# A change to a kernel

A Trainium2 kernel in raw Bass. Each change is traced through the code before it is run; then its result is given, and at the end why.

## The inputs

From the reference program:

~~~python
D_MODEL = 1024
BATCH = 1
SEQ = 256
DEPTH = 1
CHUNK = 64
D_POOL = D_MODEL // 2
POOL_WINDOWS = (2, 4, 8, 16)
POOL_GROUPS = len(POOL_WINDOWS)
POOL_GROUP_DIM = D_POOL // POOL_GROUPS
D_CONV = D_MODEL // 2
CONV_WIDTH = 3
D_IN = D_POOL + 3 * D_CONV + 2 * D_MODEL
N_KEYS = 128
N_EXPERTS = N_KEYS * N_KEYS
PEER_HEADS = 8
PEER_QUERY_DIM = 256
PEER_HALF = PEER_QUERY_DIM // 2
PEER_TOPK = 16
PEER_TOKEN_BLOCK = 128
RMS_EPS = 1e-6
DEPTH_2 = 2
N_A_LAYERS = DEPTH_2 // 2
N_B_LAYERS = DEPTH_2 - N_A_LAYERS
MEM_LEN = 256
MEM_HEADS = 4
MEM_HEAD_DIM = 64
MEM_W = MEM_HEADS * MEM_HEAD_DIM
MIX_W = D_MODEL
MAIN_W = MIX_W - MEM_W
GLA_HEADS = 4
GLA_DV = MAIN_W // GLA_HEADS
GLA_DK = GLA_DV // 2
GLA_RANK = 16
GLA_GATE_NORM = 16.0
GLA_CHUNK = 16
NSA_HEADS = 12
NSA_GROUPS = 4
NSA_HEAD_DIM = MAIN_W // NSA_HEADS
NSA_REP = NSA_HEADS // NSA_GROUPS
CMP_BLOCK = 32
CMP_STRIDE = 16
CMP_HIDDEN = 128
SEL_BLOCK = 64
SEL_TOPK = 16
WINDOW = 512
Q_BLOCK = 64
REL_BUCKETS = 32
def setup_inputs(seed=0):
    out = dict(first_inputs(seed))
    for name, value in second_inputs(seed + 1).items():
        if name != "x":
            out[name + "_2"] = value
    return out
def setup_inputs(seed=0):
    import zlib
    import numpy as np
    out = dict(_drawn_inputs(seed))
    spreads = {}
    factors = {'pool_scale': 3.101,
     'norm_mix_2': 5.157,
     'norm_mem_2': 8.0,
     'norm_ffn_2': 4.96,
     'conv_b_2': 8.0,
     'gla_b_gate_2': 8.0,
     'gla_out_norm_2': 8.0,
     'kv_norm_2': 8.0,
     'cmp_pos_2': 20.031,
     'cmp_b1_2': 200.0,
     'cmp_b2_2': 200.0,
     'final_norm_2': 22.917,
     'rel_bias_2': 3.903}
    for name, (base, spread) in spreads.items():
        noise = np.random.default_rng([zlib.crc32(name.encode()), seed]).standard_normal(out[name].shape)
        drawn = base * np.exp(spread * noise) if base else spread * noise
        out[name] = jnp.asarray(drawn.astype(out[name].dtype))
    for name, factor in factors.items():
        out[name] = (out[name] * factor).astype(out[name].dtype)
    return out
~~~

## The kernel

This version passes the check below. Parts that the changes do not touch are left out, as marked.

~~~python
import concourse.bass as bass
from concourse import mybir
from contextlib import ExitStack
S = 256
D = 1024
KT = D // 128
TT = S // 128
HEADS, TOPK, NKEYS = 8, 16, 128
UNITS = TT * HEADS
NBUF = 8
DEEP = 4
PAIRS = TOPK // 2
# ... lines 13 to 17 left out
GH, DK, DV = 4, 96, 192
# ... lines 19 to 21 left out
ACT_, DVE_ = "act", "dve"
# ... lines 23 to 29 left out
for _name, _c, _w in STREAM:
    SLOT0[_name] = _n
    _n += _c
GROUPS = [("mean_x", 1, DVE_), ("wina", 4, ACT_), ("mean_mem", 1, DVE_), ("win", 12, ACT_), ("bias", 2, ACT_), ("poolmap", 2, ACT_), ("mix", 8, DVE_),
# ... lines 34 to 41 stand in the diff
          ("mean_f0", 1, DVE_), ("ffn0", PLAIN, DVE_), ("mean_kv", 1, DVE_), ("kvc", 2, ACT_), ("nsamq", 1, ACT_), ("nsagl", 1, ACT_),
          ("cmp_hid", 1, ACT_), ("nsaq0", 1, ACT_), ("cmp_out", 1, DVE_), ("nsaq1", 1, ACT_), ("nsaq2", 1, ACT_),
          ("kvs0", 1, ACT_), ("cmp_s", 1, DVE_), ("kvs1", 1, ACT_), ("kvs2", 1, ACT_), ("cmp_pT", 1, ACT_), ("kvs3", 1, ACT_),
          ("wout1", 4, DVE_), ("mean_f1", 1, DVE_), ("ffn1", PLAIN, DVE_), ("mean_out", 1, DVE_)]
GROUP0, TAKER, TAKEN = {}, [], []
for _name, _c, _e in GROUPS:
    GROUP0[_name] = len(TAKER)
# ... lines 49 to 56 left out
        elif _name in ("wqa", "wqb", "wqc", "wqd", "wout", "wout0", "wout1", "memkv", "kvc", "nsamq", "nsagl"):
            USED.append(("group", GROUP0[_name] + _s + 1))
        elif _name in ("nsaq", "kvs"):
# ... lines 60 to 68 left out
        elif _name in ("glalr", "glamq"):
# ... lines 70 to 94 left out
class Steps:
    def __init__(self, eng, sem):
        self.eng, self.sem, self.n, self.at = eng, sem, 0, None
    def __call__(self, ins):
        ins.then_inc(self.sem, 1)
        self.n += 1
    def join(self):
        self.eng.wait_ge(self.sem, self.n if self.at is None else self.at + (self.n - self.n0))
# ... lines 103 to 109 left out
def program(nc, a, out):
# ... lines 111 to 114 left out
    with ctx:
        def sb(name, shape, dt=f32):
            return ctx.enter_context(nc.sbuf_tensor(name, shape, dt))
        def sem(name):
            return ctx.enter_context(nc.semaphore(name))
        wring = sb("wring", [128, RING, SLOT])
        xT = sb("xT", [128, KT, S])
        hT = sb("hT", [128, KT, S])
        cst = sb("cst", [128, CST_W])
        prm = sb("prm", [128, PRM_W])
        memk = sb("memk", [128, 2, 2, S])
        memv = sb("memv", [128, 2, TT, 256])
# ... lines 127 to 132 stand in the diff
        def phase(at=0):
            free["at"] = at
        def take(*shape, rows=128):
# ... lines 136 to 149 left out
        def C(name, w, rows=128):
            return cst[0:rows, CST[name]:CST[name] + w]
        def P(name, i=0, w=1, rows=128):
            return prm[0:rows, PRM[name] + i:PRM[name] + i + w]
        ident = C("ident", 128)
# ... lines 155 to 157 left out
        memn = [take(KT, S), take(KT, S)]
# ... lines 159 to 176 left out
        diag = take(4, 2, 128)
# ... lines 178 to 193 left out
        gate = take(DEEP, 16)
        dot = take(DEEP, 16)
        act2 = take(2, 2)
# ... lines 197 to 202 stand in the diff
        gk = take(GH, S, rows=DK)
        gg = take(2 * GH, S, rows=DK)
        gmq = take(2, S)
        glr = take(S, rows=16)
# ... lines 207 to 225 left out
        sqF = take(KT, S)
# ... lines 227 to 241 left out
        sqE = take(KT, S)
# ... lines 243 to 279 left out
        bank = [ctx.enter_context(nc.psum_tensor(f"bank{b}", [128, 512], f32)) for b in range(4)]
        wide = ctx.enter_context(nc.psum_tensor("wide", [128, 4, 512], f32))
        x_in = [sem("x_in0"), sem("x_in1")]
        prm_in = sem("prm_in")
        loaded = sem("loaded")
        more_in = sem("more_in")
        late = sem("late")
        w_full = [sem(f"w_full{r}") for r in range(RING)]
        group_full = sem("group_full")
        freed = {ACT_: sem("freed_by_act"), DVE_: sem("freed_by_dve")}
        zeroed = sem("zeroed")
        fence = {e: sem(f"fence_{e}") for e in ("pool", "dve")}
        squared = sem("squared")
        rooted = sem("rooted")
        normed = sem("normed")
        gained, folded, scaled = sem("gained"), sem("squares_folded"), sem("scaled_by_rstd")
        sact, sdve = sem("act_steps"), sem("dve_steps")
        pool_done, conv_done = sem("pool_done"), sem("conv_done")
        mixed = sem("mixed")
        added = sem("added")
        h2_ready = sem("h2_ready")
        idx_ready, fs_ready, gexp_ready = sem("idx_ready"), sem("fs_ready"), sem("gexp_ready")
# ... lines 302 to 307 stand in the diff
        a_s, a_m, a_e, a_p, a_t, a_c, a_o, a_done = [sem(n) for n in (
            "att_scores", "att_max", "att_exp", "att_probs", "att_turned", "att_probsT", "att_sum", "att_out")]
        f_lin, f_conv, f_silu, f_hid, f_down, f_sum = [sem(n) for n in (
            "ffn_lin", "ffn_conv", "ffn_silu", "ffn_hidden", "ffn_down", "ffn_summed")]
        c_moved, c_b, c_v, c_e, c_x, c_p = [sem(n) for n in (
            "cmp_windows_moved", "cmp_hidden_bias", "cmp_values", "cmp_shifted", "cmp_exp", "cmp_probs")]
        n_s, n_m, n_e, n_p, n_t, n_c, n_o, n_done = [sem(n) for n in (
            "nsa_scores", "nsa_max", "nsa_exp", "nsa_probs", "nsa_turned", "nsa_probsT", "nsa_sum", "nsa_out")]
        w_sums, h_sums, prod, kept, joined = [sem(n) for n in (
            "weight_sums", "hidden_sums", "products", "products_kept", "products_joined")]
        stored = sem("stored")
# ... lines 319 to 331 left out
        def _(sp):
            for h in range(2):
                sp.dma_start(xT[:, 4 * h:4 * h + 4, :], a["xT"][:, 4 * h:4 * h + 4, :]).then_inc(x_in[h], 16)
                if h == 0:
                    sp.dma_start(cst[:], a["cst"]).then_inc(loaded, 16)
            for name, slots, width in STREAM:
# ... lines 338 to 343 stand in the diff
                        sp.wait_ge({"group": group_full, "down": f_down, "sum": f_sum}[kind], more + count)
                    sp.dma_start(wring[:, (n0 + s) % RING, 0:width], a[name][slot]).then_inc(w_full[(n0 + s) % RING], 16)
                rounds = (slots - RING) // RING if slots >= 3 * RING else 0
                for s in range(RING if rounds else 0):
                    load(s, s)
                    if name == "win" and s == 1:
                        sp.dma_start(prm[:], a["prm"]).then_inc(prm_in, 16)
                if name == "win":
                    sp.dma_start(memT, a["memT"]).then_inc(more_in, 16)
                    sp.dma_start(invcnt, a["invcnt"]).then_inc(more_in, 16)
# ... lines 354 to 361 left out
            for n in range(4):
                sp.wait_ge(normed, 8 * 10 + 2 * n + 2)
                sp.dma_start(out[:, 2 * n:2 * n + 2, :], hT[:, 2 * n:2 * n + 2, :]).then_inc(stored, 16)
            sp.wait_ge(stored, 64)
        @block.gpsimd
        def _(pool):
            def gather(u):
                pool.wait_ge(idx_ready, u + 1)
                pool.sem_inc(fence["pool"])
                for r in range(TOPK):
                    n = u * TOPK + r
                    if n >= NBUF:
                        pool.wait_ge(v_used, n - NBUF + 1)
# ... lines 375 to 378 left out
            def fold(sq_, before):
                for n in range(1, 4):
                    pool.wait_ge(squared, before + n + 1)
                    if n > 1:
                        pool.wait_ge(folded, fold.n)
                    nc.gpsimd.tensor_tensor(sq_[:, 0:2, :], sq_[:, 0:2, :], sq_[:, 2 * n:2 * n + 2, :], ALU.add).then_inc(folded, 1)
                    fold.n += 1
            fold.n = 0
            def weight_sums(layer, n):
# ... lines 388 to 396 left out
                TT_(s1, a21, a22, ALU.add).then_inc(w_sums, 1)
# ... lines 398 to 402 left out
            def hidden_sums(layer, norms):
                b11, b12, b21, b22 = [hT[:, 4 * kh:4 * kh + 4, 128 * t:128 * t + 128] for kh in range(2) for t in range(2)]
                t1, t2, t3, t4 = [hsum[:, q] for q in range(4)]
                pool.wait_ge(normed, norms)
# ... lines 407 to 418 left out
            rows = a["rows"].tensor
            pool.dma_start(onehots, a["onehot"]).then_inc(onehot_in, 16)
            fold(sq, 0)
            fold(sqm, 4)
            pool.wait_ge(freed[ACT_], TAKEN[GROUP0["bias"] + 1])
            pool.dma_start(a["rows"], tb).then_inc(bias_dram, 16)
            pool.dma_start(a["turned"],
                           tb[:, 512:896].unsqueeze(1).broadcast_to([12, 128, 384])).then_inc(bias_dram, 16)
            pool.wait_ge(bias_dram, 32)
            fold(sq, 8)
# ... lines 429 to 434 stand in the diff
            for n in range(LEVELS - 1):
                m = 1 << n
                pool.wait_ge(g_cs, 1 if m <= 8 else 2)
                if n >= 3:
                    pool.wait_ge(g_qk, n - 2)
                c = cs[0 if m <= 8 else 1].rearrange("p h (c j) -> p (h c) j", j=2 * m)
# ... lines 441 to 447 stand in the diff
            for i in range(6):
                pool.dma_start(biasC[15 * i:15 * i + 15], bass.AP(rows, ((i % 2) * 3 + i // 2) * 896, [[16, NC], [6 * 896, 2], [1, S]]))\
# ... lines 450 to 462 stand in the diff
            steps = Steps(act, sact)
            def copy(o, i, scale=1.0, func=ACT.Copy, bias=None):
                kw = {"bias": bias} if bias is not None else {}
                return nc.scalar.activation(o, i, func, scale=scale, **kw)
            def full(stage, i=0):
                act.wait_ge(group_full, GROUP0[stage] + i + 1)
                return bank[(GROUP0[stage] + i) % 4]
            def halves(b, rows=128):
                return b[0:rows, :].rearrange("p (a t) -> p a t", a=2)
            def square(o, i, wait, at):
                for n in range(4):
                    act.wait_ge(wait, at[n])
                    copy(o[:, 2 * n:2 * n + 2, :], i[:, 2 * n:2 * n + 2, :], func=ACT.Square).then_inc(squared, 1)
            def root(stage, i=0, rows=128, n=S):
                b = full(stage, i)[0:rows, 0:n]
                copy(b, b, func=ACT.Sqrt, bias=eps[0:rows]).then_inc(rooted, 1)
            act.preload_act_table(ACT.Sqrt)
            for n in range(4):
                act.wait_ge(x_in[n // 2], 16)
                copy(sq[:, 2 * n:2 * n + 2, :], xT[:, 2 * n:2 * n + 2, :], func=ACT.Square).then_inc(squared, 1)
            act.wait_ge(zeroed, 6)
            root("mean_x")
            square(sqm, memT, more_in, [32] * 4)
            for i in range(8):
                b = full("wina", i) if i < 4 else full("win", i - 4)
                if i < 2:
                    act.wait_ge(scaled, i + 1)
                if i == 0:
# ... lines 491 to 496 stand in the diff
                for s in range(4):
                    act.wait_ge(group_full, i * 4 + (GROUP0["win"] + s + 5))
                    copy(zg[:, bass.ds(i * 8 + 2 * s, 2), :], halves(bank[(GROUP0["win"] + s) % 4]),
                         func=ACT.Sigmoid).then_inc(freed[ACT_], 1)
            for i in range(2):
                n = 512 if i == 0 else 384
                copy(tb[:, 512 * i:512 * i + n], full("bias", i)[0:12, 0:n])\
# ... lines 504 to 512 left out
            def queries(i, b):
                copy(qTa[:, 2 * i:2 * i + 2, :], halves(b)).then_inc(freed[ACT_], 1)
            def exps(u):
                k = u % DEEP
                act.wait_ge(fs_ready, u + 1)
                nc.scalar.activation(gexp[:, k, :], fs[:, k, :], ACT.Exp, bias=negm[:, k:k + 1],
                                     accum_out=gsum[:, k:k + 1]).then_inc(gexp_ready, 1)
            def keep_scores(stage, i, t, c):
                u = t * HEADS + 2 * c
                copy(scores[:, u:u + 2, :], halves(full(stage, i))).then_inc(freed[ACT_], 1)
# ... lines 523 to 528 stand in the diff
                elif u == 1 and p == 1:
                    queries(6, full("wqd", 2))
                elif (u, p) in ((1, 7), (2, 1)):
                    c = 2 if u == 1 else 3
                    for t in range(TT):
                        keep_scores("scores_d", 2 * (c - 2) + t, t, c)
                elif u in (2, 3) and p == 5:
# ... lines 536 to 541 stand in the diff
            queries(1, full("wqb"))
            keep_head("scores_b", 1)
            exps(0)
            for i in range(2):
                queries(2 + i, full("wqc", i))
            exps(1)
            for t in range(TT):
                keep_scores("scores_c", t, t, 1)
            queries(4, full("wqd", 0))
            for u in range(UNITS):
# ... lines 552 to 557 stand in the diff
                    if n >= 4:
                        act.wait_ge(v_used, 2 * n - 6)
                    for e in range(2):
                        ins = copy(diag[:, n % 4, e, :], ident, scale=wv[:, k, 2 * p + e:2 * p + e + 1])
                    ins.then_inc(diags, 1)
                    if u == HEADS and p == 0:
                        act.wait_ge(v_used, HEADS * TOPK)
                        copy(peer_o[:, 0, 0:512], wide[:, 2, :]).then_inc(peer_out, 1)
# ... lines 566 to 577 stand in the diff
                E, _, m, s_, _, _, _ = job_bufs(layer)
                act.wait_ge(a_m, J + 1)
                for j in range(2):
                    src = wide[:, J % 2, j * S:(j + 1) * S]
# ... lines 582 to 586 left out
            def turned(J):
# ... lines 588 to 590 left out
                copy(Pt[:, J % 2], wide[:, 2, :].rearrange("p (a b) -> p a b", b=128)).then_inc(a_c, 1)
            def summed(J):
# ... lines 593 to 596 left out
                copy(mo[lo:lo + 64, h // 2, :], wide[lo:lo + 64, 3, 0:S]).then_inc(a_done, 1)
            def decay(n):
                act.wait_ge(g_dif, n + 1)
                steps(copy(dec[n % 3], dec[n % 3], func=ACT.Abs))
                steps.join()
                copy(dec[n % 3], dec[n % 3], func=ACT.Exp, scale=-1.0 / 16).then_inc(g_exp, 1)
            def keep_v(i):
                c, t = divmod(i, 2)
# ... lines 605 to 612 stand in the diff
                if h % 2:
# ... lines 614 to 619 stand in the diff
            steps.join()
            steps(copy(ge, ge, func=ACT.Exp, scale=-1.0))
            steps.join()
            copy(ge, ge, func=ACT.Ln, bias=1.0).then_inc(g_l, 1)
            copy(gq[:, 2:4, :], halves(full("gla_qk1", 0), DK), scale=float(DK) ** -0.5).then_inc(freed[ACT_], 1)
            copy(gk[:, 0:2, :], halves(full("gla_qk1", 1), DK)).then_inc(freed[ACT_], 1)
            for n in range(3):
                decay(n)
            copy(gk[:, 2:4, :], halves(full("gla_qk1", 2), DK)).then_inc(freed[ACT_], 1)
            keep_v(0)
            copy(gmq, halves(full("gla_mq")), scale=0.125).then_inc(freed[ACT_], 1)
# ... lines 631 to 652 left out
            for n in range(2):
                copy(sqC[0:DK, 4 * n:4 * n + 4, :], wide[0:DK, 2 * n:2 * n + 2, :].rearrange("p a (b t) -> p (a b) t", b=2),
                     func=ACT.Square).then_inc(g_sq, 1)
# ... lines 656 to 660 left out
            def ffn(stage, layer):
# ... lines 662 to 684 left out
                def keep_product(j):
# ... lines 686 to 689 left out
                    copy(p1s, bank[(g0 + 3) % 4][:, 0:128]).then_inc(kept, 1)
# ... lines 691 to 742 left out
            def keep_kv(i):
                copy(ksw[:, i] if i < 2 else vsw[:, i - 2], halves(full(f"kvs{i}"))).then_inc(freed[ACT_], 1)
# ... lines 745 to 751 left out
            def nsa_turned(J):
# ... lines 753 to 756 left out
                copy(nP[:, J % 2, 0:blocks, :], wide[:, 2, 0:blocks * 128].rearrange("p (a b) -> p a b", b=128)).then_inc(n_c, 1)
# ... lines 758 to 801 left out
        def _(dve):
            steps = Steps(dve, sdve)
            V = nc.vector
            def full(stage, i=0):
                dve.wait_ge(group_full, GROUP0[stage] + i + 1)
                return bank[(GROUP0[stage] + i) % 4]
            def halves(b, rows=128):
                return b[0:rows, :].rearrange("p (a t) -> p a t", a=2)
            def norm(stage, src, outs):
                b = full(stage)
                norm.n += 1
                dve.wait_ge(rooted, norm.n)
                steps(V.reciprocal(b[:, 0:S], b[:, 0:S]))
                steps.join()
                for dst, gain, col in outs:
                    for k in range(KT):
                        V.scalar_tensor_tensor(out=dst[:, k, :], in0=src[:, k, :], scalar=P(gain, col + k), in1=b[:, 0:S],
                                               op0=ALU.mult, op1=ALU.mult).then_inc(normed, 1)
                dve.drain().then_inc(freed[DVE_], 1)
            norm.n = 0
            def gain(dst, src, col, k):
                V.tensor_scalar(dst[:, k, :], src[:, k, :], col[:, k:k + 1], None, ALU.mult).then_inc(gained, 1)
            def inverse(stage):
                b = full(stage)
                norm.n += 1
                dve.wait_ge(rooted, norm.n)
                V.reciprocal(rstd[:], b[:, 0:S]).then_inc(freed[DVE_], 1)
                dve.wait_ge(freed[DVE_], TAKEN[GROUP0[stage]])
            def scale(stage, i=0):
                b = full(stage, i)
                V.tensor_tensor(halves(b), halves(b), rstd[:].unsqueeze(1).broadcast_to([128, 2, S]), ALU.mult).then_inc(scaled, 1)
            def finish(dst, src, col):
                for k in range(KT):
                    V.scalar_tensor_tensor(out=dst[:, k, :], in0=src[:, k, :], scalar=col[:, k:k + 1], in1=rstd[:],
                                           op0=ALU.mult, op1=ALU.mult).then_inc(normed, 1)
# ... lines 837 to 840 left out
            V.memset(eps[:], EPS).then_inc(zeroed, 1)
            dve.wait_ge(loaded, 16)
            for k in range(KT):
                dve.wait_ge(x_in[k // 4], 16)
                gain(xg0, xT, C("g_mix", 8), k)
            inverse("mean_x")
            scale("wina", 0)
            finish(hT, xT, C("g_mix", 8))
# ... lines 849 to 854 stand in the diff
            dve.wait_ge(more_in, 32)
            src = zp[0]
            for g in range(4):
                dst = zp[1 + g % 2]
                sh = 1 << g
                steps(V.tensor_tensor(dst[:, g:4, 16:16 + S], src[:, g:4, 16:16 + S], src[:, g:4, 16 - sh:16 - sh + S], ALU.add))
# ... lines 861 to 876 left out
            V.tensor_tensor(convT, cy, zc[:, 4:8, :], ALU.mult).then_inc(conv_done, 1)
            dve.wait_ge(freed[ACT_], TAKEN[GROUP0["poolmap"] + 1])
            dve.wait_ge(conv_done, 1)
            for m in range(KT):
# ... lines 881 to 883 left out
                V.tensor_tensor(mixtmp[:, m % 2], halves(b), zg.rearrange("p (g k) t -> p g k t", g=2)[:, :, m, :],
                                ALU.mult).then_inc(freed[DVE_], 1)
                dve.wait_ge(freed[DVE_], TAKEN[GROUP0["mix"] + m])
                V.tensor_tensor(mT[:, m, :], mixtmp[:, m % 2, 0, :], mixtmp[:, m % 2, 1, :], ALU.add).then_inc(mixed, 1)
            def add_groups(stage, dst, col):
                for i in range(4):
                    b = full(stage, i)
                    V.tensor_tensor(xT[:, 2 * i:2 * i + 2, :], halves(b), xT[:, 2 * i:2 * i + 2, :], ALU.add)\
                        .then_inc(added, 1)
                    add_groups.n += 1
                    dve.drain().then_inc(freed[DVE_], 1)
                    dve.wait_ge(added, add_groups.n)
# ... lines 896 to 900 left out
            V.tensor_tensor(qTa[:, 0:2, :], halves(full("wqa")), rstd[:].unsqueeze(1).broadcast_to([128, 2, S]), ALU.mult)\
                .then_inc(freed[DVE_], 1)
            finish(hT, xT, P("g_ffn", 0, 8))
            def join():
                steps.join()
                dve.sem_inc(fence["dve"])
            def select(u, step):
# ... lines 908 to 943 left out
                elif step == 7:
                    join()
                    steps(V.max_index(pos[:, 8:16], fs[:, k, 8:16], flat_w))
                    V.tensor_scalar(negm[:, k:k + 1], fs[:, k, 0:1], -1.0, None, ALU.mult).then_inc(fs_ready, 1)
# ... lines 948 to 964 left out
                elif step == 12:
                    join()
                    V.scalar_tensor_tensor(out=idx[:, u, :], in0=eij[:, 0, :], scalar=float(NKEYS), in1=eij[:, 1, :],
                                           op0=ALU.mult, op1=ALU.add).then_inc(idx_ready, 1)
            def weigh(u):
                k = u % DEEP
                for r in range(TOPK):
# ... lines 972 to 974 left out
                    V.tensor_tensor_reduce(out=G[:, n % NBUF, 0:D], in0=G[:, n % NBUF, 0:D],
                                           in1=wide[:, 0:2, :].rearrange("p a b -> p (a b)"),
                                           scale=1.0, scalar=0.0, op0=ALU.mult, op1=ALU.add,
                                           accum_out=dot[:, k, r:r + 1]).then_inc(dots, 1)
                    if r == 0:
                        dve.wait_ge(gexp_ready, u + 1)
                        steps(V.reciprocal(ginv[:, k:k + 1], gsum[:, k:k + 1]))
                        join()
                        steps(V.tensor_scalar(gate[:, k, :], gexp[:, k, :], ginv[:, k:k + 1], None, ALU.mult))
                    elif u + 2 < UNITS:
# ... lines 985 to 1008 stand in the diff
            dve.wait_ge(h2_ready, 1)
            for u in range(UNITS):
                if u == HEADS:
                    dve.wait_ge(h2_ready, 2)
# ... lines 1013 to 1022 stand in the diff
            steps.join()
            for n in range(2):
                V.tensor_tensor_scan(cs[n].rearrange("p h t -> p (h t)"), reset[:, n, :], xg.rearrange("p h t -> p (h t)"),
                                     0.0, ALU.mult, ALU.add).then_inc(g_cs, 1)
            def decayed(n):
                if n >= 2:
                    dve.wait_ge(group_full, GROUP0[f"gla_p{n - 1}"] + 2)
                elif n == 0:
                    dve.wait_ge(freed[ACT_], TAKEN[GROUP0["gla_qk1"] + 2])
                dve.wait_ge(g_exp, n + 1)
                V.tensor_tensor(qe[n % 2], gq, dec[n % 3], ALU.mult)
                V.tensor_tensor(ke[n % 2], gk, dec[n % 3], ALU.mult).then_inc(g_qk, 1)
            def keep_pairs(level):
                for t in range(TT if level < LEVELS - 1 else 1):
# ... lines 1037 to 1041 left out
                    else:
                        dve.wait_ge(freed[DVE_], TAKEN[GROUP0[f"gla_p{level - 1}"] + t])
                        ins = V.copy_predicated(pairs[:, t], lvmask[:, level - 1, :].bitcast(u32).unsqueeze(1).broadcast_to(
                            [128, GH, 128]), bv)
                    ins.then_inc(freed[DVE_], 1)
# ... lines 1047 to 1090 left out
            for h in range(GH):
                b = full("gla_ms", h // 2)
                if h % 2 == 0:
                    norm.n += 1
                    dve.wait_ge(rooted, norm.n)
# ... lines 1096 to 1099 left out
                if h % 2:
                    dve.drain().then_inc(freed[DVE_], 1)
# ... lines 1102 to 1148 left out
                    def join(o, product_, own, i, after=0):
                        dve.wait_ge(prod, n * 7 + (7 * m0 + product_))
                        if after:
                            dve.wait_ge(joined, n * 7 + (7 * m0 + after))
                        V.tensor_tensor(o, own, i, ALU.add).then_inc(joined, 1)
# ... lines 1154 to 1290 left out
        def _(pe):
            MM = nc.tensor.matmul
            def begin(stage, i=0):
                g = GROUP0[stage] + i
                if g >= 4:
                    pe.wait_ge(freed[TAKER[g - 4]], TAKEN[g - 4])
                return bank[g % 4]
            def slot(name, i):
                n = SLOT0[name] + i
                pe.wait_ge(w_full[n % RING], 16 * (n // RING + 1))
                return wring[:, n % RING, :]
            def mean(stage, src, before):
                b = begin(stage)
                for k in range(KT):
                    if k % 2 == 0:
                        pe.wait_ge(squared, before + k // 2 + 1)
                    ins = MM(b[:, 0:S], C("mean_d", 128), src[:, k, :], start=k == 0, stop=k == KT - 1)
                ins.then_inc(group_full, 1)
# ... lines 1309 to 1323 left out
            def project(w, src, b, rows=128, tiles=2, kt=KT, width=None, norms=None):
                width = width or rows
                for m in range(tiles):
                    for k in range(kt):
                        if norms is not None and m == 0:
                            pe.wait_ge(normed, norms + k + 1)
                        ins = MM(b[0:rows, m * S:(m + 1) * S], w[:, (m * kt + k) * width:(m * kt + k) * width + rows],
                                 src[:, k, :], start=k == 0, stop=k == kt - 1)
                return ins
            def done(ins, stage=None):
                ins.then_inc(group_full, 1)
# ... lines 1335 to 1343 left out
            with pe.Fori(0, 3) as i:
                for s in range(4):
                    g = GROUP0["win"] + s
                    pe.wait_ge(freed[ACT_], i * 4 + (TAKEN[GROUP0["wina"] + 1] + s))
                    if s == 3:
                        pe.wait_ge(freed[DVE_], TAKEN[GROUP0["mean_mem"]])
# ... lines 1350 to 1352 left out
            pe.wait_ge(prm_in, 16)
# ... lines 1354 to 1402 left out
            def between(u, p):
# ... lines 1404 to 1415 left out
                elif u in (2, 3) and p % 2:
                    l = u - 2
                    i, m = divmod(p // 2, 2)
                    if u == 2 and p == 1:
                        pe.wait_ge(normed, 32)
                    b = begin("memkv", 2 * l + i) if m == 0 else bank[(GROUP0["memkv"] + 2 * l + i) % 4]
                    w = slot("memkv", 2 * l + i)
                    ins = values_half(w, memn[l], b, m) if i else half(w, memn[l], b, m)
# ... lines 1424 to 1437 stand in the diff
                    for j in range(2):
                        hp = 2 * h + j
                        ins = MM(b[:, (2 * t + j) * 128:(2 * t + j + 1) * 128], qTa[:, hp, t * 128:(t + 1) * 128],
                                 w[:, hp * 128:(hp + 1) * 128], start=True, stop=True)
                done(ins)
            w = slot("wqa", 0)
            done(raw(w, xg0, begin("wqa"), 8, ("mean_ffn", sq, 9)))
            w = slot("keysa", 0)
            pe.wait_ge(freed[DVE_], TAKEN[GROUP0["wqa"]])
# ... lines 1447 to 1460 left out
            done(project(slot("wqd", 0), hT, b))
            for u in range(UNITS):
                for p in range(PAIRS):
                    n = u * PAIRS + p
                    if u == HEADS - 1 and p == PAIRS - 1:
                        pe.wait_ge(dots, HEADS * TOPK)
# ... lines 1467 to 1487 stand in the diff
                b = begin(f"gla_v{i}")
                for k in range(KT):
                    ins = MM(b[:, 0:384], hT[:, k, t * 128:(t + 1) * 128], w[:, k * 384:(k + 1) * 384],
                             start=k == 0, stop=k == KT - 1)
                done(ins)
# ... lines 1493 to 1506 left out
            def give():
                pe.wait_ge(a_done, JOBS0.stop)
                pe.wait_ge(freed[ACT_], TAKEN[GROUP0["gla_v3"]])
                pe.wait_ge(freed[DVE_], TAKEN[GROUP0["gla_p8"]])
# ... lines 1511 to 1551 left out
            def values(J):
# ... lines 1553 to 1555 left out
                if J:
                    pe.wait_ge(a_done, J)
                for j in range(2):
                    for k in range(TT):
# ... lines 1560 to 1568 stand in the diff
                    b = begin("gla_gate", h // 2)
# ... lines 1570 to 1575 stand in the diff
            pair(0)
            gla_v(0)
            done(project(slot("glamq", 0), hT, begin("gla_mq")))
            pair(1)
            pe.wait_ge(freed[ACT_], TAKEN[GROUP0["gla_mq"]])
# ... lines 1581 to 1620 left out
            def ffn(stage, layer, norms, gains, mean):
# ... lines 1622 to 1628 left out
                def up_seven(j, k):
# ... lines 1630 to 1651 left out
                    if not later:
                        pe.wait_ge(h_sums, 4 * layer + 4)
                        pe.wait_ge(freed[DVE_], TAKEN[g0 + 2])
# ... lines 1655 to 1678 left out
                pe.wait_ge(normed, norms)
# ... lines 1680 to 1809 left out
            pe.wait_ge(freed[DVE_], TAKEN[GROUP0["cmp_out"]])
# ... lines 1811 to 1842 left out
                if J in BETWEEN:
                    wout1(*BETWEEN[J])
            nsa_values(len(NSA) - 1)
# ... lines 1846 to 1852 stand in the diff
    return t.transpose(0, 2, 1, 3).reshape(nt // 2, 128, 2 * kt * width)
def moving(w):
    return w.reshape(w.shape[0] // 128, 128, -1).transpose(1, 0, 2).reshape(1, 128, -1)
# ... lines 1856 to 1880 left out
    rows = np.zeros((10, 128, D), f)
# ... lines 1882 to 1955 left out
def kernel(**inputs):
# ... lines 1957 to 1963 left out
    a["rows"] = nc.dram_tensor("rows_dram", (12, 896), f32, kind="Internal").ap()
# ... lines 1965 to 1970 left out
~~~

## The check

Each version is built for the chip and then run in the instruction-level simulator with its race detector on. The run must end, and the outputs must be finite and agree with the reference within bounds. A version can fail by a data race, a semaphore race, a deadlock, NaN or inf, wrong values, a read of memory that it has not written, or a refusal by the build. The simulator fills memory that was never written with NaN and refuses most reads of bytes that still belong to an earlier tile.

## Change 1, to the kernel above

~~~diff
--- before.py
+++ after.py
@@ -34,8 +34,8 @@
           ("wout", 4, DVE_), ("mean_ffn", 1, DVE_), ("wqa", 1, DVE_), ("scores_a", 1, ACT_),
           ("wqb", 1, ACT_), ("scores_b", 1, ACT_), ("wqc", 2, ACT_), ("scores_c", 2, ACT_), ("wqd", 4, ACT_), ("scores_d", 4, ACT_),
           ("memkv", 4, ACT_),
-          ("peer_back", 4, DVE_), ("mean_fin", 1, DVE_), ("mean_mix0", 1, DVE_), ("gla_lr", 1, ACT_), ("gla_qk0", 1, ACT_),
-          ("gla_gate", 2, ACT_), ("gla_qk1", 3, ACT_), ("gla_p0", 2, DVE_), ("gla_v0", 1, ACT_), ("gla_mq", 1, ACT_), ("gla_p1", 2, DVE_),
+          ("peer_back", 2, DVE_), ("gla_lr", 1, ACT_), ("mean_mix0", 1, DVE_), ("gla_qk0", 1, ACT_),
+          ("gla_gate", 2, ACT_), ("mean_fin", 1, DVE_), ("gla_qk1", 3, ACT_), ("gla_p0", 2, DVE_), ("gla_v0", 1, ACT_), ("gla_mq", 1, ACT_), ("gla_p1", 2, DVE_),
           ("gla_p2", 2, DVE_), ("gla_v1", 1, ACT_), ("gla_p3", 2, DVE_), ("gla_p4", 2, DVE_), ("gla_v2", 1, ACT_), ("gla_p5", 2, DVE_),
           ("gla_p6", 2, DVE_), ("gla_v3", 1, ACT_), ("gla_p7", 2, DVE_), ("gla_p8", 1, DVE_), ("gla_g0", 1, ACT_), ("gla_g1", 1, ACT_),
           ("gla_ms", 2, DVE_), ("gla_g2", 1, ACT_), ("gla_g3", 1, ACT_), ("wout0", 4, DVE_),
@@ -127,6 +127,7 @@
         zero = sb("zero", [128, 512], bf16)
         eps = sb("eps", [128, 1])
         rstd = sb("rstd", [128, S])
+        fin = sb("fin", [128, 3, KT])
         AW = 31900
         arena = sb("arena", [128, AW])
         free = {"at": 0}
@@ -197,6 +198,8 @@
         wv = take(DEEP, 16)
         qTa = arena[:, 0:16 * S].rearrange("p (a b) -> p a b", b=S)
         peer_o = arena[:, 0:TT * D].rearrange("p (a b) -> p a b", b=D)
+        xgm = arena[:, 2048:4096].rearrange("p (k t) -> p k t", t=S)
+        sq_both, sq_fin = memn
         phase()
         sqC = take(KT, S)
         gq = take(GH, S, rows=DK)
@@ -302,6 +305,8 @@
         g_full = [sem(f"g_full{b}") for b in range(NBUF)]
         dots, gelu, wts, diags, v_used = sem("dots"), sem("gelu"), sem("wts"), sem("diags"), sem("v_used")
         peer_out = sem("peer_out")
+        v_low, low_out, turned_back = sem("v_low_half"), sem("low_half_out"), sem("turned_back")
+        gained0, scaled0, sq_done, fin_done = sem("gained_mix0"), sem("scaled_mix0"), sem("squares_both"), sem("squares_fin")
         onehot_in, bias_dram = sem("onehot_in"), sem("bias_dram")
         g_l, g_cs, g_dif, g_exp, g_qk, g_done, g_sq, g_out = [sem(n) for n in (
             "gate_logs", "gate_sums", "gla_to_middle", "gla_decay", "gla_decayed", "gla_summed", "gla_squared", "gla_out")]
@@ -338,6 +343,8 @@
                 n0 = SLOT0[name]
                 def load(slot, s, more=0):
                     if name == "glalr":
+                        sp.wait_ge(dots, TOPK * UNITS - 28)
+                    elif name == "glaqk" and slot == 1:
                         sp.wait_ge(dots, TOPK * UNITS - 2)
                     if n0 + s >= RING:
                         kind, count = USED[n0 + s - RING]
@@ -429,6 +436,16 @@
             pool.wait_ge(normed, 32)
             for u in range(UNITS):
                 gather(u)
+            def squares_fin(t, adds):
+                T_ = slice(128 * t, 128 * t + 128)
+                pool.wait_ge(added, adds)
+                nc.gpsimd.tensor_tensor(sq_fin[:, :, T_], xT[:, :, T_], xT[:, :, T_], ALU.mult).then_inc(fin_done, 1)
+                for n in range(1, 4):
+                    pool.wait_ge(fin_done, 4 * t + n)
+                    nc.gpsimd.tensor_tensor(sq_fin[:, 0:2, T_], sq_fin[:, 0:2, T_], sq_fin[:, 2 * n:2 * n + 2, T_], ALU.add)\
+                        .then_inc(fin_done, 1)
+            squares_fin(0, 6)
+            squares_fin(1, 8)
             pool.wait_ge(normed, 40)
             pool.dma_start(reset, a["reset"]).then_inc(late, 16)
             pool.dma_start(lvmask, a["lvmask"]).then_inc(late, 16)
@@ -441,7 +458,7 @@
                 nc.gpsimd.tensor_tensor(dec[n % 3].rearrange("p h (c j) -> p (h c) j", j=2 * m), c,
                                         c[:, :, m - 1:m].broadcast_to([DK, GH * S // (2 * m), 2 * m]), ALU.subtract)\
                     .then_inc(g_dif, 1)
-            fold(sqF, 20)
+            fold(sqF, 12)
             pool.wait_ge(added, 12)
             pool.dma_start(w1, a["w1"]).then_inc(late, 16)
             pool.dma_start(biasT, bass.AP(a["turned"].tensor, 127, [[383, 128], [128 * 384, 12], [1, S]])).then_inc(late, 16)
@@ -450,13 +467,13 @@
                     .then_inc(late, 16)
             pool.dma_start(kvx.rearrange("p a k t -> p (a k) t")[:, :, S - 16:S + 16], a["pos"]).then_inc(late, 16)
             sums(0, 56)
-            fold(sqE, 24)
+            fold(sqE, 16)
             pool.wait_ge(freed[ACT_], TAKEN[GROUP0["kvc"] + 1])
             for base in range(2):
                 for half in range(2):
                     pool.dma_start(kvx[64 * half:64 * half + 64, base, :, 0:S - 16],
                                    kvc[64 * base:64 * base + 64, :, 16 * half:16 * half + S - 16]).then_inc(c_moved, 16)
-            fold(sqF, 28)
+            fold(sqF, 20)
             sums(1, 80)
         @block.scalar
         def _(act):
@@ -491,6 +508,10 @@
                     act.wait_ge(zeroed, 4)
                 if i == 4:
                     root("mean_mem")
+                    act.wait_ge(prm_in, 16)
+                    steps(copy(fin[:, 0, :], P("g_final", 0, 8), func=ACT.Square))
+                    steps.join()
+                    steps(copy(fin[:, 1, :], fin[:, 0, :], func=ACT.Sqrt, bias=eps[:]))
                 dst = zp[0][:, 2 * i:2 * i + 2, 16:16 + S] if i < 2 else zc[:, 2 * i - 4:2 * i - 2, :]
                 copy(dst, halves(b)).then_inc(freed[ACT_], 1)
             with act.Fori(0, 2) as i:
@@ -523,6 +544,9 @@
             def memory(i):
                 dst = memv[:, i // 2] if i % 2 else memk[:, i // 2]
                 copy(dst, halves(full("memkv", i))).then_inc(freed[ACT_], 1)
+            def both(t, k):
+                return copy(sq_both[:, k, 128 * t:128 * t + 128], xT[:, k, 128 * t:128 * t + 128], func=ACT.Square,
+                            scale=fin[:, 1, k:k + 1])
             def evict(u, p):
                 if u < 2 and p == 5:
                     queries(5 + 2 * u, full("wqd", 1 + 2 * u))
@@ -536,6 +560,13 @@
                     memory(2 * (u - 2))
                 elif u in (3, 4) and p == 2:
                     memory(2 * (u - 3) + 1)
+                elif u == HEADS + 1 and p < 4:
+                    if p == 0:
+                        act.wait_ge(added, 6)
+                        steps.join()
+                    for k in (2 * p, 2 * p + 1):
+                        ins = both(0, k)
+                    ins.then_inc(sq_done, 1)
             def keep_head(stage, h):
                 copy(scores.rearrange("p (t h) n -> p t h n", t=TT)[:, :, h, :], halves(full(stage))).then_inc(freed[ACT_], 1)
             keep_head("scores_a", 0)
@@ -552,6 +583,14 @@
                 k = u % DEEP
                 for p in range(PAIRS):
                     n = u * PAIRS + p
+                    if n == UNITS * PAIRS - 1:
+                        for e in range(2):
+                            act.wait_ge(dots, 2 * n + 1 + e)
+                            copy(act2[:, p % 2, e:e + 1], dot[:, k, 2 * p + e:2 * p + e + 1], func=ACT.Gelu).then_inc(gelu, 1)
+                            act.wait_ge(wts, n + 1 + e)
+                            act.wait_ge(v_used, 2 * n - 6)
+                            copy(diag[:, n % 4, e, :], ident, scale=wv[:, k, 2 * p + e:2 * p + e + 1]).then_inc(diags, 1)
+                        continue
                     act.wait_ge(dots, 2 * n + 2)
                     copy(act2[:, p % 2, :], dot[:, k, 2 * p:2 * p + 2], func=ACT.Gelu).then_inc(gelu, 1)
                     act.wait_ge(wts, n + 1)
@@ -566,12 +605,12 @@
                     evict(u, p)
                 if u + 2 < UNITS:
                     exps(u + 2)
-            act.wait_ge(v_used, UNITS * TOPK)
-            copy(peer_o[:, 1, 0:512], wide[:, 2, :]).then_inc(peer_out, 1)
+            act.wait_ge(v_low, 1)
+            copy(peer_o[:, 1, 0:512], wide[:, 2, :]).then_inc(low_out, 1)
             act.preload_act_table(ACT.Sqrt)
-            square(memn[0], xT, added, [7, 7, 8, 8])
-            root("mean_fin")
-            square(sqC, xT, normed, [34, 36, 38, 40])
+            for k in range(KT):
+                act.wait_ge(added, 7 + k // 4)
+                both(1, k).then_inc(sq_done, 1)
             root("mean_mix0")
             def expo(J):
                 layer, kind, h, tt = JOBS[J]
@@ -605,8 +644,13 @@
                 copy(gv[:, t, 384 * c:384 * c + 384], full(f"gla_v{i}")[:, 0:384]).then_inc(freed[ACT_], 1)
             def keep_g(i):
                 copy(gg[:, 2 * i:2 * i + 2, :], halves(full(f"gla_g{i}"), DK), func=ACT.Silu).then_inc(freed[ACT_], 1)
-            copy(glr, full("gla_lr")[0:16, 0:S]).then_inc(freed[ACT_], 1)
-            copy(gq[:, 0:2, :], halves(full("gla_qk0"), DK), scale=float(DK) ** -0.5).then_inc(freed[ACT_], 1)
+            b = full("gla_lr")
+            act.wait_ge(scaled0, 1)
+            act.wait_ge(fin_done, 8)
+            copy(glr, b[0:16, 0:S]).then_inc(freed[ACT_], 1)
+            b = full("gla_qk0")
+            act.wait_ge(scaled0, 2)
+            copy(gq[:, 0:2, :], halves(b, DK), scale=float(DK) ** -0.5).then_inc(freed[ACT_], 1)
             for h in range(GH):
                 b = full("gla_gate", h // 2)
                 ins = copy(xg[:, h, :], b[0:DK, (h % 2) * S:(h % 2 + 1) * S], func=ACT.Identity, bias=P("b_gate", h, rows=DK))
@@ -614,6 +658,7 @@
                     ins.then_inc(freed[ACT_], 1)
                 else:
                     steps(ins)
+            root("mean_fin")
             steps.join()
             act.wait_ge(freed[ACT_], TAKEN[GROUP0["gla_gate"] + 1])
             steps(copy(ge, xg, func=ACT.Abs))
@@ -849,6 +894,7 @@
             scale("wina", 1)
             dve.wait_ge(prm_in, 16)
             dve.wait_ge(more_in, 32)
+            V.tensor_tensor(fin[:, 2, :], P("g_final", 0, 8), P("norm_mix", 0, 8), ALU.mult)
             norm("mean_mem", memT, [(memn[0], "norm_mem", 0), (memn[1], "norm_mem", 8)])
             dve.wait_ge(freed[ACT_], TAKEN[GROUP0["wina"] + 1])
             dve.wait_ge(zeroed, 5)
@@ -985,24 +1031,35 @@
                         select(u + 2, r - 1)
                     if r == 1:
                         steps.join()
-                    if r % 2:
+                    if u * PAIRS + p == UNITS * PAIRS - 1:
+                        dve.wait_ge(gelu, u * PAIRS + p + 1 + r % 2)
+                        V.tensor_tensor(wv[:, k, r:r + 1], act2[:, p % 2, r % 2:r % 2 + 1], gate[:, k, r:r + 1], ALU.mult).then_inc(wts, 1)
+                    elif r % 2:
                         dve.wait_ge(gelu, u * PAIRS + p + 1)
                         V.tensor_tensor(wv[:, k, 2 * p:2 * p + 2], act2[:, p % 2, :], gate[:, k, 2 * p:2 * p + 2],
                                         ALU.mult).then_inc(wts, 1)
                     if u == HEADS and r == 1:
                         keep_sum(0)
                     if u == HEADS and r in (5, 7):
-                        add_back(r // 2 - 2)
+                        add_back(r // 2 - 2, full("peer_back", r // 2 - 2))
+                    if u == HEADS and r in (9, 11):
+                        gain0(r // 2 - 4)
             def keep_sum(t):
                 dve.wait_ge(v_used, HEADS * TOPK * (t + 1))
                 V.tensor_copy(peer_o[:, t, 512:1024], wide[:, 3, :]).then_inc(peer_out, 1)
-            def add_back(n):
+            def add_back(n, b):
                 t, k = divmod(n, 2)
-                b = full("peer_back", n)
                 o = xT[:, 4 * k:4 * k + 4, t * 128:t * 128 + 128]
                 V.tensor_tensor(o, b[:].rearrange("p (k q) -> p k q", k=4), o, ALU.add).then_inc(added, 1)
                 add_groups.n += 1
-                dve.drain().then_inc(freed[DVE_], 1)
+                if n < 2:
+                    dve.drain().then_inc(freed[DVE_], 1)
+            def gain0(n):
+                t, k4 = divmod(n, 2)
+                dve.wait_ge(added, 5 + n)
+                for k in range(4 * k4, 4 * k4 + 4):
+                    V.tensor_scalar(xgm[:, k, 128 * t:128 * t + 128], xT[:, k, 128 * t:128 * t + 128], fin[:, 2, k:k + 1], None,
+                                    ALU.mult).then_inc(gained0, 1)
             for u in range(2):
                 for step in range(13):
                     select(u, step)
@@ -1013,10 +1070,16 @@
                 weigh(u)
             keep_sum(1)
             for n in range(2, 4):
-                add_back(n)
+                dve.wait_ge(turned_back, n - 1)
+                add_back(n, wide[:, n - 2, :])
+                gain0(n)
+            inverse("mean_mix0")
+            b = full("gla_lr")
+            V.tensor_tensor(b[0:16, 0:S], b[0:16, 0:S], rstd[0:16, :], ALU.mult).then_inc(scaled0, 1)
+            finish(hT, xT, fin[:, 2, :])
+            b = full("gla_qk0")
+            V.tensor_tensor(halves(b, DK), halves(b, DK), rstd[0:DK, :].unsqueeze(1).broadcast_to([DK, 2, S]), ALU.mult).then_inc(scaled0, 1)
             norm("mean_fin", xT, [(xT, "g_final", 0)])
-            dve.wait_ge(normed, 40)
-            norm("mean_mix0", xT, [(hT, "norm_mix", 0)])
             dve.wait_ge(g_l, 1)
             dve.wait_ge(late, 32)
             steps(V.scalar_tensor_tensor(out=xg, in0=xg, scalar=0.0, in1=ge, op0=ALU.min, op1=ALU.subtract))
@@ -1424,14 +1487,35 @@
                     if m:
                         done(ins)
                 elif u == HEADS and p in (1, 2):
-                    back(p - 1)
-            def back(n):
+                    done(back(p - 1, begin("peer_back", p - 1)))
+                elif u == HEADS + 2 and p == 1:
+                    mean_both(0, begin("mean_mix0"), 4)
+                elif u == UNITS - 1 and p == 2:
+                    pe.wait_ge(gained0, 8)
+                    lead("gla_lr", begin("gla_lr"), slot("glalr", 0), 16, 0, 0)
+                elif u == UNITS - 1 and p in (4, 6):
+                    b = begin("gla_qk0") if p == 4 else bank[GROUP0["gla_qk0"] % 4]
+                    lead("gla_qk0", b, slot("glaqk", 0), DK, p // 2 - 2, 0)
+            def back(n, b):
                 t, k4 = divmod(n, 2)
-                b = begin("peer_back", n)
                 for k in range(4):
                     ins = nc.tensor.transpose(b[:, k * 128:(k + 1) * 128],
                                               peer_o[:, t, (4 * k4 + k) * 128:(4 * k4 + k + 1) * 128], ident)
-                done(ins)
+                return ins
+            def mean_both(t, b, squares):
+                for k in range(KT):
+                    pe.wait_ge(sq_done, squares + t * (k + 1))
+                    ins = MM(b[:, 128 * t:128 * t + 128], C("mean_d", 128), sq_both[:, k, 128 * t:128 * t + 128],
+                             start=k == 0, stop=k == KT - 1)
+                return ins
+            def lead(stage, b, w, rows, m, t):
+                for k in range(KT):
+                    if t and stage == "gla_lr":
+                        pe.wait_ge(gained0, 8 + k + 1)
+                    ins = MM(b[0:rows, m * S + 128 * t:m * S + 128 * t + 128],
+                             w[:, (m * KT + k) * rows:(m * KT + k + 1) * rows], xgm[:, k, 128 * t:128 * t + 128],
+                             start=k == 0, stop=k == KT - 1)
+                return ins
             def score_head(stage, h, w):
                 b = begin(stage)
                 for t in range(TT):
@@ -1467,21 +1551,30 @@
                         token_rows(1)
                     if u == HEADS and p == 0:
                         pe.wait_ge(peer_out, 2)
-                    pe.wait_ge(diags, n + 1)
+                    end = n == UNITS * PAIRS - 1
                     for e in range(2):
+                        if e == 0 or end:
+                            pe.wait_ge(diags, n + 1 + e)
                         r = 2 * n + e
                         for h in range(2):
+                            if end and e and h:
+                                ins.then_inc(v_low, 1)
                             ins = MM(wide[:, 2 + h, :], diag[:, n % 4, e, :], G[:, r % NBUF, D + 512 * h:D + 512 * (h + 1)],
                                      start=r % (HEADS * TOPK) == 0, stop=r % (HEADS * TOPK) == HEADS * TOPK - 1)
                         ins.then_inc(v_used, 1)
                     between(u, p)
-            pe.wait_ge(peer_out, 4)
-            for n in range(2, 4):
-                back(n)
-            mean("mean_fin", memn[0], 12)
-            mean("mean_mix0", sqC, 16)
+            pe.wait_ge(dots, UNITS * TOPK)
+            pe.wait_ge(low_out, 1)
+            back(2, wide[:, 0, :]).then_inc(turned_back, 1)
+            pe.wait_ge(peer_out, 3)
+            back(3, wide[:, 1, :]).then_inc(turned_back, 1)
+            done(lead("gla_lr", bank[GROUP0["gla_lr"] % 4], slot("glalr", 0), 16, 0, 1))
+            done(mean_both(1, bank[GROUP0["mean_mix0"] % 4], 4))
+            for m in range(2):
+                ins = lead("gla_qk0", bank[GROUP0["gla_qk0"] % 4], slot("glaqk", 0), DK, m, 1)
+            done(ins)
             def gla_qk(stage, i, slot_):
-                done(project(slot("glaqk", slot_), hT, begin(stage, i), rows=DK))
+                done(project(slot("glaqk", slot_), hT, begin(stage, i), rows=DK, norms=None if i else 32))
             def gla_v(i):
                 c, t = divmod(i, 2)
                 w = slot("glav", c)
@@ -1560,9 +1653,6 @@
                         ins = MM(wide[:, 3, j * 128:(j + 1) * 128], memv[:, layer, k, h // 2 * 128:(h // 2 + 1) * 128],
                                  Pt[:, J % 2, 2 * j + k, :], start=k == 0, stop=k == TT - 1)
                 ins.then_inc(a_o, 1)
-            b = begin("gla_lr")
-            done(project(slot("glalr", 0), hT, b, rows=16, tiles=1, norms=40))
-            gla_qk("gla_qk0", 0, 0)
             pe.wait_ge(freed[ACT_], TAKEN[GROUP0["gla_lr"]])
             for h in range(GH):
                 if h % 2 == 0:
@@ -1570,6 +1660,11 @@
                 ins = MM(b[0:DK, (h % 2) * S:(h % 2 + 1) * S], P("w_gate_up", DK * h, DK, rows=16), glr, start=True, stop=True)
                 if h % 2:
                     done(ins)
+            b = begin("mean_fin")
+            pe.wait_ge(fin_done, 8)
+            for k in range(2):
+                ins = MM(b[:, 0:S], C("mean_d", 128), sq_fin[:, k, :], start=k == 0, stop=k == 1)
+            done(ins)
             for i in range(3):
                 gla_qk("gla_qk1", i, i + 1)
             pe.wait_ge(freed[ACT_], TAKEN[GROUP0["gla_qk1"] + 2])
@@ -1846,7 +1941,7 @@
             for half in range(2):
                 wout1(KT - 1, half)
             ffn("ffn1", 1, 80, 32, ("mean_f1", sqF, 18))
-            mean("mean_out", sqF, 32)
+            mean("mean_out", sqF, 24)
 def pack(w, width=128):
     kt, nt = w.shape[0] // 128, w.shape[1] // width
     t = w.reshape(kt, 128, nt, width).transpose(2, 1, 0, 3).reshape(nt // 2, 2, 128, kt * width)
~~~

### Trace

1. The hunks, in order.
- GROUPS: `peer_back` 4→2, `gla_lr` before `mean_mix0`, `mean_fin` after `gla_gate`. Banks and DVE's later TAKEN counts move.
- `fin` [128,3,8], `xgm` = arena 2048:4096, `sq_both, sq_fin = memn`. Seven semaphores.
- SP: `glalr` waits dots 228, `glaqk` slot 1 waits dots 254.
- Pool: `squares_fin`; `fold` bases 12, 16, 20.
- ACT: `fin[:,0:2]`, `both`, `evict` at u=9, split last pair, `v_low`/`low_out`, waits before `glr` and `gq`, `root("mean_fin")` later.
- DVE: `fin[:,2]`, single-column last weights, `gain0`, `add_back` from `wide`, new norm order.
- PE: `mean_both`, `lead`, transposes into `wide[:,0]` and `wide[:,1]`, new `mean_fin`, `mean_out` base 24.

2. Group numbers. Let P be `peer_back` 0. New: lr P+2, mix0 P+3, qk0 P+4, gate P+5 and P+6, fin P+7, qk1 from P+8. `done` order on PE: back 0, back 1, lr, mix0, qk0, gate 0, gate 1, fin, qk1. That equals list order, although `begin("mean_mix0")` runs at u=10, before `begin("gla_lr")` at u=15. Begins wait on g-4: mix0 on memkv 3 (ACT, u=4), qk0 on `peer_back` 0, gate 1 on lr, fin on mix0, qk1 on qk0, gate 0 and gate 1. DVE frees back 0, back 1, mix0 (in `inverse`), fin (the drain in `norm`), and `add_back` for n≥2 no longer increments. ACT frees lr, qk0, gate 0, gate 1. Both match TAKEN.

3. Does the early part-group lose data? `mean_both(0)` fills columns 0:128 of bank P+3 and `mean_both(1)` columns 128:256 with `start` at k=0. The PSUM page of the Trainium skill says that `first_mm` clears bits and not data; the t=0 sum is complete and nothing adds to it again. The same holds for lr (0:128, 128:256) and qk0 (0:128, 256:384, then 128:256, 384:512). Weight offset `(m*KT+k)*rows` equals that of `project`.

4. `fin`. ACT waits `prm_in`, 16 at i==4. Could SP fail to issue prm? ACT has already passed `square(sqm, memT, more_in, [32]*4)`, and SP issues memT after prm, so no. fin0=g², a join, fin1=sqrt(g²+eps). `steps.join()` at u=9, p=0 covers fin1 before `scale=` reads it. fin2 on DVE has no increment of its own, but the `norm` drain follows and DVE later waits its own `freed` in the mix loop. `gain0` comes long after.

5. Algebra. Old: x' = x·r·gf, then x'·r'·gm. With 1/r² = mean x²+eps, hT = x·gf·gm/sqrt(mean(x²gf²)+eps·mean x²+eps²). New: mean of x²(gf²+eps), plus eps in `root`. The difference is eps against eps², negligible beside gf².

6. Last pair, n=127. dots are 255 and 256; ACT waits `2*n+1+e` = 255, 256. gelu reaches 128, 129; DVE waits 128 at r=14 and 129 at r=15. wts reach 128, 129, and ACT waits those. diags likewise; PE waits 128 at e=0, 129 at e=1. The diag reuse wait 248 covers n=123, whose matmuls end at v_used 248. For n=126 all counts end at 127 as before. No cycle: r=14's chain needs nothing of r=15.

7. `v_low` goes on the e=1, h=0 matmul, before `ins` is rebound to h=1, which carries v_used. ACT then reads `wide[:,2]` while PE writes `wide[:,3]`: different banks. `back(2, wide[:,0,:])` waits dots 256 (last DVE read of `wide[:,0:2]`) and `low_out`; back(3) waits `peer_out` 3, made of two at t=0 and `keep_sum(1)`. DVE waits `turned_back` 1, then 2. Does a later attention write to `wide` meet `add_back`'s reads? PE's `mean_both(1)` waits sq_done 12, which ACT gives only after `added` 8. Closed.

8. `xgm`. Arena 2048:4096 is the upper half of `qTa`. DVE writes t=0 at u=8 after `full("peer_back", ...)`, and PE finished scores before those groups. `peer_o` ends at 2048. `gained0`: 4 each, 8 after t=0, 9 to 16 for t=1; PE waits 8 and then 8+k+1. `gq` starts at 2048 and `gk` at 3072, on the same bytes: ACT writes `gq` only after `full("gla_qk0")`, whose increment sits on the last matmul that reads `xgm`.

9. memn reuse. PE's last memn reads are memkv at u=3. `both(0,k)` and `squares_fin(0, 6)` wait added 6 (4 from wout, 2 from add_back). sq_done: 4 at u=9, then 8 more. fin_done: 1,2,3,4 for t=0 with waits 1,2,3; 5 to 8 for t=1 with waits 5,6,7. The sums land in chunks 0:2, which is what PE multiplies after fin_done 8.

10. Could `glr` overwrite `sq_fin` before PE reads it? Phase offsets: gq 2048, gk 3072, gg 4096, gmq 6144, glr 6656:6912. The lines placing memn are left out. If memn follows `qTa` at 4096, `sq_fin` is 6144:8192, and live chunks 0:2 are exactly gmq's bytes; glr is chunk 2, dead at fin_done 8, which ACT waits for. gmq is written after `full("gla_mq")`, behind `mean_fin`. `ge` is written after `root("mean_fin")`. The added wait fits this layout; the printed lines alone do not fix it.

11. xT and hT. `norm("mean_fin")` rewrites xT after a group that waits fin_done 8, so Pool's reads are over; ACT's end before `root("mean_mix0")`. hT is now normed 33..40: `gla_qk1` 0 waits `norms=32` plus k+1. Pool's normed 40 still follows all uses of G, diag and wv. Root order mix0, fin matches DVE's `norm.n` order. `scaled0` 1 and 2 gate glr and gq; DVE needs nothing from ACT between them.

12. squared: 12 before, eight removed, so folds start at 12, 16, 20 and `mean_out` at 24. folded stays 18 at `mean_f1`. SP: slot `glaqk` 0 needs dots 228 and older groups only, so PE at u=15 gets it while dots continue. The `USED` entry for glaqk is left out; qk0 to qk1 is now four groups apart, formerly three, so it must go by name.

13. Space grows by 96 bytes per partition, too small to sum. Pool touches no PSUM. Each DVE in-place scaling has one PSUM input.

14. No fault follows from the printed lines. The riskiest new access is ACT's `glr` write near `sq_fin`, closed by `act.wait_ge(fin_done, 8)` under the likely memn placement; next is `gq` over `xgm`, closed by `full("gla_qk0")`. The forecast is a pass, with residual risk of a race in the unseen arena offsets.

Verdict before the run: it passes the check (chance of passing: 80 in 100).

### Result

The version passed the check.

## Why change 1 passed

A near version deadlocked:

~~~text
DeadlockException: Deadlock detected!
simulate(): machine quiescent with 37 timeline(s) still parked — deadlock:
  core 0 I-1705: parked on SemWait { wait: SyncWait { sync_type: semaphore, id: 127, ant_name: Some("added"), wait_mode: sem_ge_imm, wait_value: Some(8), wait_reg: None }, receive_overhead_ns: 35 }
  core 0 I-170: parked on SemWait { wait: SyncWait { sync_type: semaphore, id: 110, ant_name: Some("group_full"), wait_mode: sem_ge_imm, wait_value: Some(58), wait_reg: None }, receive_overhead_ns: 0 }
[cut]
~~~

From that version to this one:

~~~diff
--- before.py
+++ after.py
@@ -1033,5 +1033,5 @@
                         steps.join()
                     if u * PAIRS + p == UNITS * PAIRS - 1:
-                        dve.wait_ge(gelu, n)
+                        dve.wait_ge(gelu, u * PAIRS + p + 1 + r % 2)
                         V.tensor_tensor(wv[:, k, r:r + 1], act2[:, p % 2, r % 2:r % 2 + 1], gate[:, k, r:r + 1], ALU.mult).then_inc(wts, 1)
                     elif r % 2:
~~~

The easiest place to break is the last expert pair, where one increment for two columns becomes two. ACT posts `gelu` once for each of pairs 0 to 126, then twice, so it ends at 129. In `weigh` the line `dve.wait_ge(gelu, u * PAIRS + p + 1 + r % 2)` asks 15·8+7+1 = 128 at r = 14 and 129 at r = 15. ACT's first post needs `dots` 255; its second needs `dots` 256 and stands behind ACT's waits for `wts` 128 and `v_used` 248. DVE gives `wts` 128 at r = 14 and `dots` 256 before its wait for 129, so each wait can be met.

The near version waits for `n`. Inside `weigh` that name indexes `G` per expert; its assignment is left out, but `n = u * TOPK + r`, here 254, is the likely value. ACT posts 128 and then waits for `wts` 128, which DVE gives only after its own wait, so `gelu` stops at 128. PE lacks `diags` 128 and never finishes the last pair.

The message shows the consequences. By the code `added` stands at 6, four from `wout` and two from `add_back`, so the wait for 8 (likely Pool's `squares_fin(1, 8)`) never ends. `gla_lr` is group index 57, so `group_full` 58 needs its `done`, issued after that pair; I-170 is likely SP waiting to reuse a slot. The DVE wait itself is not in the printed part. The rule, a wait above every reachable count never ends, comes from the code.

On a chip. No chip run of this version is shown, and a pass in the simulator leaves that open.

The trace in hindsight. The forecast was right. Step 6 decided it: it matched `gelu` 128 and 129 to the two DVE waits and followed the chain through `wts` and `diags`, the very place where the near version hangs. Step 10 rested on a guessed place for `memn`, and step 12 on an unprinted `USED` entry. The pass shows no race found in the simulator at either place, without confirming the guessed offsets. Step 14 ranked the arena overlaps as riskiest, while the near version broke on the count of step 6.

To carry over. When the last pair of a loop is split into two increments, recompute every wait on that semaphore in the producer's unit, and check that an index such as `n` does not mean pairs on one engine and single experts on another.
